# A change to a kernel

A Trainium2 kernel in Tile. Each change is traced through the code before it is run; then its result is given, and at the end why.

## The inputs

From the reference program:

~~~python
D_MODEL = 1024
BATCH = 1
SEQ = 1024
DEPTH = 1
GRID_W = 64
CTX_LEN = 256
D_HYENA = D_MODEL // 2
SHORT_CONV = 3
FILTER_BANDS = 16
FILTER_EMB = 1 + 2 * FILTER_BANDS
FILTER_ORDER = 64
DECAY_TARGET = 1e-2
FAST_DECAY_PCT = 0.3
SLOW_DECAY_PCT = 1.5
HEAD_DIM = 64
D_ATTN = D_MODEL // 2
N_HEADS = D_ATTN // HEAD_DIM
N_KV_HEADS = N_HEADS // 4
GQA_GROUP = N_HEADS // N_KV_HEADS
D_KV = N_KV_HEADS * HEAD_DIM
WINDOW = 128
BLOCK = 128
NB_SIDE = WINDOW // BLOCK
KEYS_PER_BLOCK = (2 * NB_SIDE + 1) * BLOCK
ROPE_BASE = 10000.0
NEG_INF = -1e30
N_BRANCHES = 2
IN_SPLITS = (3 * D_HYENA, 3 * D_HYENA + D_ATTN, 3 * D_HYENA + D_ATTN + D_KV, 3 * D_HYENA + D_ATTN + 2 * D_KV)
IN_COLS = IN_SPLITS[-1] + N_BRANCHES * D_MODEL
N_GROUPS = 4
EXPERTS_PER_GROUP = 4
N_EXPERTS = N_GROUPS * EXPERTS_PER_GROUP
TOP_K = 2
D_EXPERT = D_MODEL // 4
LN_EPS = 1e-5
DEEPNORM_ALPHA = (2.0 * DEPTH) ** 0.25
DEEPNORM_BETA = (8.0 * DEPTH) ** -0.25
~~~

The reference program's inputs, by name, type and shape:

~~~text
x: float32 [1, 1024, 1024]
c: float32 [1, 1024]
ctx: float32 [1, 256, 1024]
c_ctx: float32 [1024]
ada_w: float32 [1, 1024, 6144]
ada_b: float32 [1, 6144]
w_in: float32 [1, 1024, 4352]
hy_conv_w: float32 [1, 3, 1, 1536]
hy_conv_b: float32 [1, 1536]
hy_w1: float32 [1, 33, 64]
hy_b1: float32 [1, 64]
hy_w2: float32 [1, 64, 64]
hy_b2: float32 [1, 64]
hy_w3: float32 [1, 64, 64]
hy_b3: float32 [1, 64]
hy_w4: float32 [1, 64, 1024]
hy_freq: float32 [1, 64]
hy_bias: float32 [1, 512]
attn_sinks: float32 [1, 8]
w_branch_hy: float32 [1, 512, 1024]
w_branch_attn: float32 [1, 512, 1024]
w_out: float32 [1, 1024, 1024]
ln1_g: float32 [1, 1024]
ln1_b: float32 [1, 1024]
w_group: float32 [1, 1024, 4]
b_group: float32 [1, 4]
w_router: float32 [1, 1024, 16]
b_router: float32 [1, 16]
w_gate_e: float32 [1, 16, 1024, 256]
w_up_e: float32 [1, 16, 1024, 256]
w_down_e: float32 [1, 16, 256, 1024]
ln2_g: float32 [1, 1024]
ln2_b: float32 [1, 1024]
~~~

## The kernel

This version passes the check below. Parts that the changes do not touch are left out, as marked.

~~~python
import math
import numpy as np
from contextlib import ExitStack
import concourse.bass as bass
import concourse.tile as tile
from concourse import mybir
F32 = mybir.dt.float32
F32R = mybir.dt.float32r
BF16 = mybir.dt.bfloat16
I32 = mybir.dt.int32
AF = mybir.ActivationFunctionType
OP = mybir.AluOpType
AX = mybir.AxisListType.X
PSUM = bass.MemoryType.PSUM
DRAM = bass.MemoryType.DRAM
P = 128
# ... lines 17 to 19 left out
KD = 8
CTX = 256
DH = 512
NE = 16
DE = 256
# ... lines 25 to 32 stand in the diff
LN2AT = 20
MOD_H = (3, 4, 5)
NOV = 112
NTWO = 9
LN_EPS = 1e-5
# ... lines 38 to 54 left out
def _packed(phi):
# ... lines 56 to 58 left out
    V, Vs, Ha, Hb = (np.zeros((128, 128)) for _ in range(4))
# ... lines 60 to 70 left out
def _constants():
    f32 = np.float32
    c = {}
    fw = np.zeros((7, 128, 2, 3, 128), f32)
    iv = np.zeros((7, 128, 2, 2, 256), f32)
    t = np.arange(128)
    for i, phi in enumerate(LEAF_PHI):
        th = (phi + 2 * PI * t) / 128
        ang = np.outer(t, th)
        for s, m in enumerate((np.cos(ang), np.sin(ang), -np.sin(ang))):
# ... lines 81 to 83 left out
        for s, m in enumerate((np.concatenate([gr, gi], 1), np.concatenate([-gi, gr], 1))):
            iv[i, :, 0, s], iv[i, :, 1, s] = _hl(m)
    c["k_fw"], c["k_iv"] = fw.reshape(7, 128, 768), iv.reshape(7, 128, 1024)
    pf = np.zeros((128, 2, 2, 4, 128), f32)
    pi = np.zeros((128, 2, 2, 256), f32)
    for i, phi in enumerate((0, PI)):
        V, Vs, Ha, Hb, G = _packed(phi)
        for s, m in enumerate((V, Vs, Ha, Hb)):
            pf[:, i, 0, s], pf[:, i, 1, s] = _hl(m)
        G = G / 16
# ... lines 94 to 109 left out
    pair = (np.arange(128) % 64) // 2
    sgn = np.where(np.arange(128) % 2 == 0, -1.0, 1.0)
    c["k_rope"] = np.stack([np.cos(ang).T[pair], np.sin(ang).T[pair] * sgn[:, None]], 1).astype(f32).reshape(128, 2048)
    q, kk = np.arange(128)[:, None], np.arange(128)[None]
    prev, nxt = np.where(kk >= q, 0.0, NEG), np.where(kk <= q, 0.0, NEG)
# ... lines 115 to 126 stand in the diff
    plan[:, 128] = 1e9
    plan[:NOV, 128], plan[:NOV, 129], plan[:NOV, 130] = cj * 128, ce * ROWS_E + cj * 128, ce * 128
    e = np.arange(16)
    tie = 15 - e + 1e6 * (e == 0)
    plan[:, 131:147], plan[:16, 147], plan[:, 148:164], plan[:16, 164] = tie, tie, e, e * 128
    c["k_plan"] = plan
    c["k_iota"] = np.arange(1, 257)[None]
    c["k_small"] = small
    return {k: np.ascontiguousarray(v, f32) for k, v in c.items()}
def _arrays(inp):
# ... lines 137 to 139 left out
    a["ctx"] = g["ctx"][0]
    a["ada_w"] = g["ada_w"][0]
# ... lines 142 to 145 left out
    a["cols"] = np.concatenate(
# ... lines 147 to 149 left out
    a["rows"] = np.stack([g["ln1_g"][0], g["ln1_b"][0], g["ln2_g"][0], g["ln2_b"][0]])
# ... lines 151 to 153 left out
    hw = np.zeros((128, 128 * 3 + 1024), g["hy_w1"].dtype)
    w1 = g["hy_w1"][0]
    hw[:33, :64], hw[33:66, 64:128] = w1, w1
    for i, n in enumerate(("hy_w2", "hy_w3")):
# ... lines 158 to 165 left out
    wr = np.concatenate([g["w_group"][0], g["w_router"][0]], 1)
    a["w_rt"] = wr.reshape(8, 128, 20).transpose(1, 0, 2).reshape(128, 160)
# ... lines 168 to 172 left out
def weave(*streams):
    st = [[g, float(n), 0] for g, n in streams]
    while st:
        st.sort(key=lambda s: s[2] / s[1])
        s = st[0]
        try:
            next(s[0])
            s[2] += 1
        except StopIteration:
            st.remove(s)
def lead(main, fill):
    debt = 0.0
    for want in main:
        debt += want
        while debt > 0:
            c = next(fill, None)
            if c is None:
# ... lines 190 to 192 left out
    run(fill)
def both(a, b, na, nb):
    st = [[a, na, 0], [b, nb, 0]]
    while st:
        st.sort(key=lambda s: s[2] / s[1])
        x = next(st[0][0], None)
        if x is None:
            st.pop(0)
        else:
            st[0][2] += 1
            yield x
def run(g):
    for _ in g:
        pass
class K:
    def __init__(self, tc, A, out, dbg=None):
        self.tc, self.nc, self.A, self.out = tc, tc.nc, A, out
        self.dbg = dbg or {}
    def split(self, hi, lo, src):
        a = self.nc.scalar.activation(hi, src, AF.Copy)
        return a, self.nc.vector.tensor_sub(lo, src, hi.bitcast(F32))
    def mm3(self, ps, whi, wlo, xhi, xlo, first, last):
        mm = self.nc.tensor.matmul
        mm(ps, whi, xhi, start=first, stop=False)
        mm(ps, whi, xlo, start=False, stop=False)
        mm(ps, wlo, xhi, start=False, stop=last)
    def stats(self, pool, src, nm):
        nc = self.nc
        st = pool.tile([P, 2, 6], F32, name="st" + nm, tag="st")
        for h in range(2):
            nc.vector.bn_stats(st[:, h], src[:, h * 512:(h + 1) * 512])
        mv = pool.tile([P, 2], F32, name="mv" + nm, tag="mv")
        nc.vector.bn_aggr(mv, st)
        rs = pool.tile([P, 1], F32, name="rs" + nm, tag="rs")
        self.root = nc.scalar.activation(rs, mv[:, 1:2], AF.Sqrt, bias=self.eps)
        nc.vector.reciprocal(rs, rs)
        return mv[:, 0:1], rs
    def stats_act(self, pool, src, nm):
        nc = self.nc
        junk = pool.tile([P, 1024], F32, name="jk" + nm, tag="jk", bufs=1)
        s = self.sml.tile([P, 4], F32, name="sa" + nm, tag="sa")
        nc.scalar.activation(junk, src, AF.Copy, accum_out=s[:, 0:1])
        nc.vector.tensor_scalar(s[:, 1:2], s[:, 0:1], 1.0 / D, None, op0=OP.mult)
        nc.vector.tensor_scalar(s[:, 2:3], s[:, 0:1], -1.0 / D, None, op0=OP.mult)
        nc.scalar.activation(junk, src, AF.Square, bias=s[:, 2:3], accum_out=s[:, 3:4])
        rs = self.sml.tile([P, 1], F32, name="rs" + nm, tag="rs")
        nc.scalar.activation(rs, s[:, 3:4], AF.Sqrt, bias=self.eps, scale=1.0 / D)
        nc.vector.reciprocal(rs, rs)
        return s[:, 1:2], rs
    def build(self):
        tc, nc, A = self.tc, self.nc, self.A
        with ExitStack() as es:
# ... lines 245 to 254 stand in the diff
            srow = cst.tile([P, 28], F32, name="srow")
            nc.scalar.dma_start(srow, A["srow"].partition_broadcast(P))
            self.rbias, self.sink = srow[:, :20], srow[:, 20:28]
            self.eps = cst.tile([P, 1], F32, name="eps")
            nc.vector.memset(self.eps, LN_EPS)
            self.tri = cst.tile([P, P], BF16, name="tri")
            nc.vector.tensor_copy(self.tri, small[:, 128:256])
            self.ones = cst.tile([P, P], BF16, name="ones")
            nc.vector.memset(self.ones, 1.0)
            self.onec = cst.tile([P, 1], F32, name="onec")
            nc.vector.memset(self.onec, 1.0)
            self.nrm = cst.tile([P, 4], F32, name="nrm")
# ... lines 267 to 275 left out
            self.d_hy = [dt([P, 1024], f"d_hy{i}") for i in range(4)]
            self.d_row = dt([4, 1024], "d_row")
            right = lambda name: tc.tile_pool(name=name, bufs=1, side="right", reuse_waits="tile")
            wes, hes = ExitStack(), ExitStack()
            self.wp = wes.enter_context(tc.tile_pool(name="wp", bufs=2, side="right", reuse_waits="tile"))
# ... lines 281 to 303 stand in the diff
    def phase_start(self):
        tc, nc, A = self.tc, self.nc, self.A
        with ExitStack() as es:
# ... lines 307 to 343 stand in the diff
                    nc.scalar.activation(junk, x, AF.Square, bias=v[:, 1:2], accum_out=v[:, 2:3])
                    nc.scalar.activation(v[:, 3:4], v[:, 2:3], AF.Sqrt, bias=self.eps, scale=1.0 / D)
                    st[t] = v[:, 0:1], v[:, 3:4]
                else:
                    b = sb.tile([P, 2, 6], F32, name="bs", tag="bs")
                    for h in range(2):
                        nc.vector.bn_stats(b[:, h], x[:, h * 512:(h + 1) * 512])
                    v = sb.tile([P, 3], F32, name="vb", tag="vb", bufs=4)
                    nc.vector.bn_aggr(v[:, :2], b)
                    nc.scalar.activation(v[:, 2:3], v[:, 1:2], AF.Sqrt, bias=self.eps)
                    st[t] = v[:, 0:1], v[:, 2:3]
            def stat_b(x, t):
# ... lines 356 to 371 stand in the diff
            def out(k, g, pt):
# ... lines 373 to 379 stand in the diff
                        nc.tensor.transpose(pt[:, o:o + P], cn[i][:, (2 * k + kk) * P:(2 * k + kk + 1) * P], self.ident)
# ... lines 381 to 459 stand in the diff
        t = t[:, :pt.shape[-1]]
        nc.scalar.activation(t, pt, AF.Identity, bias=ad[:, k, c:c + 1], scale=ad[:, 8 + k, c:c + 1])
        if k % 2:
            nc.vector.tensor_copy(hi, t)
        else:
            nc.scalar.activation(hi, pt, AF.Identity, bias=ad[:, k, c:c + 1], scale=ad[:, 8 + k, c:c + 1])
        nc.vector.tensor_sub(lo, t, hi.bitcast(F32))
    def filter_mlp(self, sb, ps):
        nc, A, cols = self.nc, self.A, self.cols
# ... lines 469 to 473 left out
        fr = cols[:, 87:88]
        fb = self.sml.tile([P, 3], F32, name="fb", bufs=1)
        nc.vector.tensor_scalar(fb, cols[:, 84:87], fr, None, op0=OP.mult)
        cur, kk = z, 66
        for l in range(3):
            arg = T(f"arg{l}")
            for h in range(2):
                pt = ps.tile([P, 512], F32, name="pf", tag="fw", bufs=4)
                nc.tensor.matmul(pt, hw[:kk, l * P:(l + 1) * P], cur[:, h * 512:(h + 1) * 512], start=True, stop=True)
                nc.scalar.activation(arg[:, h * 512:(h + 1) * 512], pt, AF.Identity, bias=fb[:, l:l + 1], scale=fr)
# ... lines 484 to 486 left out
            nc.vector.scalar_tensor_tensor(arg, t, -TWO_PI_HI, arg, op0=OP.mult, op1=OP.add)
            nc.vector.scalar_tensor_tensor(arg, t, -TWO_PI_LO, arg, op0=OP.mult, op1=OP.add)
            nc.vector.tensor_scalar(arg, arg, 3.1415925, -3.1415925, op0=OP.min, op1=OP.max)
            cur = sb.tile([P, 1024], F32, name=f"hd{l}", tag="hd", bufs=1)
            nc.scalar.activation(cur, arg, AF.Sin)
# ... lines 492 to 500 stand in the diff
        lo = self.wp.tile([P, 8, P], F32R, name="wl" + nm, tag="wl")
        self.split(hi, lo, raw)
        self.w_ready.append((hi, lo))
    def weights(self):
# ... lines 505 to 518 stand in the diff
            for k in range(KD):
                self.mm3(ps, whi[:, k], wlo[:, k], self.hT[0][k][:, g * 512:(g + 1) * 512],
                         self.hT[1][k][:, g * 512:(g + 1) * 512], k == 0, k == KD - 1)
                if k % 2 and k < KD - 1:
                    yield 1.28
            cb(g, ps)
# ... lines 525 to 542 stand in the diff
            pp = es.enter_context(tc.tile_pool(name="qk_ps", bufs=3, space=PSUM, reuse_waits="tile"))
            rope = sb.tile([P, 2, 1024], F32, name="rope")
            nc.sync.dma_start(rope, A["k_rope"].rearrange("p (s t) -> p s t", s=2))
            swap = [i ^ 1 for i in range(32)]
            def rotate(buf):
                sw = sb.tile([P, 1024], F32, name="sw", tag="sw")
                nc.vector.stream_shuffle(sw, buf[:, :1024], swap)
# ... lines 550 to 559 stand in the diff
                    src = kb[v * 64:(v + 1) * 64]
                    own, hi, lo = slice(v * 64, v * 64 + 64), self.kk[0][v], self.kk[1][v]
# ... lines 562 to 571 stand in the diff
                for i in range(n):
                    nc.tensor.transpose(pt[:, i].rearrange("p v c -> p (v c)"), vb[:, (t0 + i) * P:(t0 + i + 1) * P],
                                        self.ident)
                hi, lo = self.vst[:, t0:t0 + n, :, :64], self.vst[:, t0:t0 + n, :, 64:]
                nc.scalar.activation(hi, pt[:, :n], AF.Copy)
                nc.vector.tensor_sub(lo, pt[:, :n], hi.bitcast(F32))
            cps.close()
            def queries():
                for c in range(4):
                    qb = sb.tile([P, 1024], F32, name=f"qb{c}", tag="qb", bufs=2)
                    yield from self.proj(self.pjp, lambda g, ps: nc.scalar.activation(qb[:, g * 512:(g + 1) * 512], ps, AF.Copy))
                    rotate(qb)
                    for v in range(2):
                        own, oth = slice(v * 64, v * 64 + 64), slice(64 - v * 64, 128 - v * 64)
                        q = self.qs[2 * c + v]
                        nc.scalar.activation(q[own], qb[own], AF.Copy, scale=0.125)
# ... lines 588 to 594 stand in the diff
            acc = T2("ac").rearrange("p a b -> p (a b)")
            c0 = 2048 + i * 512
            nc.gpsimd.memset(acc, 0.0)
            nc.sync.dma_start(acc[0:1], A["ada_b2"][:, i * 512:(i + 1) * 512])
            for k in range(KD):
                w = T2("aw2").rearrange("p a b -> p (a b)")
                nc.sync.dma_start(w, A["ada_w"][k * P:(k + 1) * P, c0:c0 + 512])
                nc.vector.scalar_tensor_tensor(acc, w, self.silc[:, k:k + 1], acc, op0=OP.mult, op1=OP.add)
                yield
            p1 = pp.tile([1, 512], F32, name="p1", **ptag)
            nc.tensor.matmul(p1, self.onec, acc, start=True, stop=True)
            nc.scalar.activation(acc[0:1], p1, AF.Identity, bias=1.0 if i // 2 == 2 else 0.0)
            nc.sync.dma_start(self.d_row[i // 2:i // 2 + 1, i % 2 * 512:i % 2 * 512 + 512], acc[0:1])
            yield
    def conv_all(self, pp, sb):
        nc, A, cols = self.nc, self.A, self.cols
        def conv(j):
# ... lines 612 to 615 left out
            w = [cols[:, 32 + 12 * i + j:33 + 12 * i + j] for i in range(4)]
            def cb(g, ps):
                nc.scalar.activation(u[:, 1 + g * 512:1 + (g + 1) * 512], ps, AF.Copy)
                nc.scalar.activation(o[:, g * 512:(g + 1) * 512], ps, AF.Identity, bias=w[3], scale=w[1])
            yield from self.proj(pp, cb)
# ... lines 621 to 630 left out
    def gates(self, pp, sb, js):
        nc = self.nc
        for j in js:
            def cb(g, ps, j=j):
# ... lines 635 to 637 left out
            yield from self.proj(pp, cb)
    def phase_att(self):
        tc, nc, A = self.tc, self.nc, self.A
        with ExitStack() as es:
            sb = es.enter_context(tc.tile_pool(name="at_sb", bufs=2, reuse_waits="tile"))
            pp = es.enter_context(tc.tile_pool(name="at_ps", bufs=2, space=PSUM, reuse_waits="tile"))
# ... lines 644 to 647 left out
            weave((self.attend(pp, sb, mk), 66), (fill(), 96))
    def attend(self, pp, sb, mk):
        nc = self.nc
        st = {}
        def scores(i):
            c, n = divmod(i, 8)
            k0 = max(n - 1, 0) * P
            W = min(n + 2, 8) * P - k0
            kv = c // 2
            sp = pp.tile([P, 1536], F32, name="sp", tag="sp", bufs=1)
            for a in range(2):
                win = sp[:, 512 - W:512] if a == 0 else sp[:, 1024:1024 + W]
                ctx = sp[:, 512:768] if a == 0 else sp[:, 768:1024]
                q = self.qs[2 * c + a][:, n * P:(n + 1) * P]
                for dst, src in ((win, slice(k0, k0 + W)), (ctx, slice(1024, 1280))):
                    for s in range(2):
                        nc.tensor.matmul(dst, q, self.kk[s][kv][:, src], start=(s == 0), stop=(s == 1))
# ... lines 665 to 668 left out
            for a in range(2):
                src = sp[:, 512 - W:768] if a == 0 else sp[:, 768:1024 + W]
# ... lines 671 to 674 left out
                nc.vector.tensor_tensor_reduce(p[:, a, :T], src, mk[:, o:o + T], 1.0, self.sink[:, h0 + a:h0 + a + 1],
# ... lines 676 to 678 left out
            for a in range(2):
                nc.scalar.activation(p[:, a, :T], p[:, a, :T], AF.Exp, bias=m[:, 2 + a:3 + a], accum_out=m[:, 6 + a:7 + a])
# ... lines 681 to 685 left out
            st[i] = (p, k0, W)
        def values(i):
            c, n = divmod(i, 8)
            kv = c // 2
            p, k0, W = st.pop(i)
# ... lines 691 to 694 left out
            for j0 in range(0, len(ch), 2):
                g = ch[j0:j0 + 2]
                pt = pp.tile([P, 512], F32, name="pt", tag="pt", bufs=2)
                for i2, cc in enumerate(g):
                    for a in range(2):
                        o = i2 * 256 + a * P
                        nc.tensor.transpose(pt[:, o:o + P], p[:, a, cc[a]:cc[a] + P], self.ident)
# ... lines 702 to 704 left out
                nc.scalar.activation(th[:, :N], pt[:, :N], AF.Copy)
                nc.vector.tensor_sub(tl[:, :N], pt[:, :N], th[:, :N].bitcast(F32))
                for i2, cc in enumerate(g):
                    for x in (th, tl):
                        last = j0 + i2 == len(ch) - 1 and x is tl
                        nc.tensor.matmul(po, self.vst[:, cc[2], kv], x[:, i2 * 256:(i2 + 1) * 256], start=first, stop=last)
# ... lines 711 to 713 left out
            nc.scalar.activation(t, po[64:128], AF.Copy)
# ... lines 715 to 724 left out
    def phase_hyena(self, hes, wes, right):
        tc, nc = self.tc, self.nc
        self.pj_bufs = 2
        with ExitStack() as es:
            sb = es.enter_context(tc.tile_pool(name="hy_sb", bufs=2, reuse_waits="tile"))
            pp = es.enter_context(tc.tile_pool(name="hy_ps", bufs=2, space=PSUM, reuse_waits="tile"))
            T2 = lambda n: sb.tile([P, 2, 256], F32, name=n, tag="P2", bufs=6)
            mod = self.mod_rows(pp, T2, dict(tag="fw", bufs=4), MOD_H)
            def main():
# ... lines 734 to 740 left out
                run(mod)
            def fill():
                yield from self.gates(pp, sb, range(16))
                hes.close()
                yh = wes.enter_context(right("yh"))
                self.yh = [[yh.tile([P, 1024], F32R, name=f"yh{s}{k}") for k in range(4)] for s in range(2)]
                with right("ya") as ya:
# ... lines 748 to 750 left out
    def at_branch(self, pp, sb, pool):
        nc = self.nc
        ya = [[pool.tile([P, 1024], F32R, name=f"ya{s}{k}") for k in range(4)] for s in range(2)]
        for k in range(4):
            r = sb.tile([P, 1024], F32, name="yr", **(dict(tag="P4", bufs=6) if k else dict(tag="hd", bufs=1)))
            nc.sync.dma_start(r, self.d_at[k])
            self.split(ya[0][k], ya[1][k], r)
        for j in range(8):
            if j % 2 == 0:
                w = self.weights()
            for h in range(2):
                hs = slice(h * 512, (h + 1) * 512)
                gt = sb.tile([P, 512], F32, name="gt", tag="P2", bufs=6)
                nc.sync.dma_start(gt, self.d_gate[8 + j][:, hs])
                ps = pp.tile([P, 512], F32, name="pb", tag="pj", bufs=2)
                for k in range(4):
                    kk = 4 * (j % 2) + k
                    self.mm3(ps, w[0][:, kk], w[1][:, kk], ya[0][k][:, hs], ya[1][k][:, hs], k == 0, k == 3)
# ... lines 769 to 772 left out
                if j % 2 and h == 0:
                    self.ahead()
                yield 1.28
    def hyena(self, pp, sb):
        nc, A = self.nc, self.A
        T8 = lambda n: sb.tile([P, 8, 256], F32, name=n, tag="P8", bufs=5)
        T4 = lambda n: sb.tile([P, 4, 256], F32, name=n, tag="P4", bufs=6)
        T2 = lambda n: sb.tile([P, 2, 256], F32, name=n, tag="P2", bufs=6)
# ... lines 781 to 790 left out
        def tree_c(T, keep):
            A, ab, cn = T4("A"), T4("ab"), T2("cn")
# ... lines 793 to 795 left out
            m = T2("m")
# ... lines 797 to 802 left out
            add(cn[:, 0], ab[:, 0], ab[:, 1])
            sub(cn[:, 1], ab[:, 0], ab[:, 1])
            return [b[:, 0::2], b[:, 1::2], ab[:, 2:], cn]
# ... lines 806 to 813 left out
        def tree_n2(T, s):
            w = PI / 8 if s == 0 else 5 * PI / 8
            lo, hi = T[:, 2 * s::4], T[:, 2 * s + 1::4]
            a, m = T2("a"), T2("m")
            copy(a[:, 0], hi[:, 1], AF.Copy, scale=-math.sin(w))
            copy(a[:, 1], hi[:, 0], AF.Copy, scale=math.sin(w))
# ... lines 820 to 823 left out
        def dft(F, z):
            h, l = z
            ps = bank("dft")
            for o, terms in ((0, ((0, 0), (2, 1))), (1, ((1, 0), (0, 1)))):
                for i, (f, r) in enumerate(terms):
                    self.mm3(ps[:, o], F[:, 0, f], F[:, 1, f], h[:, r], l[:, r], i == 0, i == 1)
# ... lines 830 to 834 left out
        def load_g(i):
            G = sb.tile([P, 2, 2, 256], F32R, name=f"G{i}", tag="G", bufs=2)
# ... lines 837 to 841 left out
        def prod(ph, pv):
            H = T2("H")
            copy(H, ph, AF.Copy)
            t1, t2, Y = T2("t1"), T2("t2"), T2("Y")
# ... lines 846 to 850 left out
        def inv(i, Y):
            G = load_g(i)
            h, l = Y
            ps = pp.tile([P, 2, 256], F32, name="inv", tag="iv", bufs=2)
            for c in range(2):
                cs = slice(c * P, (c + 1) * P)
                for r in range(2):
                    self.mm3(ps[:, c], h[:, r, cs], l[:, r, cs], G[:, 0, r], G[:, 1, r], r == 0, r == 1)
            return ps
        def combine(pl, mi, w):
            nd, m, e = T4("nd"), T2("cm"), T2("ce")
            mf, ef = m.rearrange("p a b -> p (a b)"), e.rearrange("p a b -> p (a b)")
            copy(m, mi, AF.Copy)
# ... lines 864 to 867 left out
            copy(ev[:, :, 0], mv[:, :, 1], AF.Copy, scale=math.sin(w))
            copy(ev[:, :, 1], mv[:, :, 0], AF.Copy, scale=-math.sin(w))
# ... lines 870 to 874 left out
        def filt(f, st):
            Hp, Hn = T8("Hp"), T8("Hn")
            st.update(Hp=Hp, Hn=Hn)
            w4 = sb.tile([P, 512], F32, name="w4", bufs=1)
            nc.sync.dma_start(w4, A["hyw"][:, 384 + f * 512:896 + f * 512])
            acc = sb.tile([P, 2, 256], F32, name="acc", tag="acc", bufs=1)
            for j in range(8):
                dec, sq = T2("dec"), T2("sq")
# ... lines 883 to 889 left out
                if j == 0:
                    nc.gpsimd.tensor_copy(acc, sq)
                else:
                    nc.gpsimd.tensor_tensor(acc, acc, sq, op=OP.add)
                yield 0.6
            pn = pp.tile([P, 2], F32, name="pn", tag="fw", bufs=4)
            for c in range(2):
                for s in range(2):
                    nc.tensor.matmul(pn[:, c:c + 1], acc[:, s, c * P:(c + 1) * P], self.onec, start=(s == 0), stop=(s == 1))
# ... lines 899 to 902 left out
        def signal(f, st):
# ... lines 904 to 906 left out
            V = st["V"] = T8("V")
            for t in range(0, 8, 2):
                ps = bank("vt")
                for i in range(2):
                    for c in range(2):
                        o = (t + i) * P
                        nc.tensor.transpose(ps[:, i, c * P:(c + 1) * P],
                                            vp[c].rearrange("p a b -> p (a b)")[:, o:o + P], self.ident)
                copy(V[:, t:t + 2], ps, AF.Copy)
            yield 1.0
        def cyclic(st):
            lh = tree_c(st.pop("Hp"), False)
            yield 5.0
            lv = tree_c(st["V"], True)
# ... lines 921 to 940 left out
            Yd = T2("Yd")
            for i in range(2):
                ph = bank("pk")
                for s in range(2):
                    self.mm3(ph[:, s], PF[:, i, 0, 2 + s], PF[:, i, 1, 2 + s], hh[:, i], hl[:, i], True, True)
                H = T2("H")
                copy(H, ph, AF.Copy)
                pv = bank("pk")
                for s in range(2):
                    self.mm3(pv[:, s], PF[:, i, 0, s], PF[:, i, 1, s], vh[:, i], vl[:, i], True, True)
                t = T2("t1")
# ... lines 952 to 958 left out
            for c in range(2):
                cs = slice(c * P, (c + 1) * P)
                for i in range(2):
                    self.mm3(c256[:, c], Yh[:, i, cs], Yl[:, i, cs], PG[:, i, 0], PG[:, i, 1], i == 0, i == 1)
            m, c512 = T2("cm"), T4("c512")
            copy(m, n256, AF.Copy)
            add(c512[:, 0:2], c256, m)
            sub(c512[:, 2:4], c256, m)
            cy = st["cy"] = T8("cy")
# ... lines 968 to 974 left out
        def negacyclic(st):
            Hn, V = st.pop("Hn"), st.pop("V")
# ... lines 977 to 979 left out
            N = st["N"] = []
# ... lines 981 to 996 left out
            N.append(combine(a, b, PI / 8))
# ... lines 998 to 1002 left out
            N.append(combine(a, b, 5 * PI / 8))
# ... lines 1004 to 1045 left out
    def phase_merge(self, wes):
        tc, nc, A = self.tc, self.nc, self.A
        mes = ExitStack()
        if True:
            mp = mes.enter_context(tc.tile_pool(name="mg", bufs=1, reuse_waits="tile"))
            mg = [[mp.tile([P, 1024], F32R, name=f"mg{s}{k}") for k in range(8)] for s in range(2)]
            wo = [[mp.tile([P, 1024], F32R, name=f"wo{s}{k}") for k in range(8)] for s in range(2)]
            with ExitStack() as es:
                sb = es.enter_context(tc.tile_pool(name="m_sb", bufs=2, reuse_waits="tile"))
                pp = es.enter_context(tc.tile_pool(name="m_ps", bufs=2, space=PSUM, reuse_waits="tile"))
# ... lines 1056 to 1085 left out
    def phase_out(self, mg, wo, mes):
        tc, nc, A = self.tc, self.nc, self.A
# ... lines 1088 to 1090 left out
        with ExitStack() as es:
            rp = self.rp = es.enter_context(tc.tile_pool(name="rt", bufs=1, side="right", reuse_waits="tile"))
# ... lines 1093 to 1095 left out
            wo_p = es.enter_context(tc.tile_pool(name="wo", bufs=1, side="right", reuse_waits="tile"))
            sb = es.enter_context(tc.tile_pool(name="o_sb", bufs=2, side="right", reuse_waits="tile"))
            pp = es.enter_context(tc.tile_pool(name="o_ps", bufs=2, space=PSUM, reuse_waits="tile"))
# ... lines 1099 to 1103 left out
            wr = wo_p.tile([P, 8, 20], F32, name="wr")
# ... lines 1105 to 1157 left out
                    pt = pp.tile([P, 4, P], F32, name="pt", tag="pt", bufs=2)
# ... lines 1159 to 1182 left out
            pc = pp.tile([P, 16], F32, name="pc", tag="pr", bufs=2)
# ... lines 1184 to 1189 left out
    def open_moe(self, pp):
        tc, nc, A = self.tc, self.nc, self.A
        es = self.moe_es = ExitStack()
        self.wes2 = ExitStack()
        kp = self.kp = es.enter_context(tc.tile_pool(name="g2", bufs=1, reuse_waits="tile"))
# ... lines 1195 to 1197 left out
        self.e_w = self.wes2.enter_context(tc.tile_pool(name="e_w", bufs=2, reuse_waits="tile"))
# ... lines 1199 to 1210 left out
    def route(self, pp, lg, t0, t1):
        nc, sml = self.nc, self.sml
        G = t1 - t0
# ... lines 1214 to 1272 left out
        d, gs = new([G, 4]), new([G, 1])
# ... lines 1274 to 1283 left out
        nc.vector.scalar_tensor_tensor(s, e, 1.0, gs, op0=OP.add, op1=OP.mult)
# ... lines 1285 to 1369 left out
        tc, nc, A = self.tc, self.nc, self.A
# ... lines 1371 to 1418 left out
    def phase_moe(self):
        tc, nc, A = self.tc, self.nc, self.A
        kp, g2, ew = self.kp, self.g2, self.e_w
        fp = self.moe_es.enter_context(tc.tile_pool(name="ln2", bufs=1, side="right", reuse_waits="tile"))
        self.ln2 = [fp.tile([P, 1024], F32, name=f"ln2{i}") for i in range(2)]
        with self.wes2, ExitStack() as es:
            sb = es.enter_context(tc.tile_pool(name="e_sb", bufs=2, reuse_waits="tile"))
            pp = es.enter_context(tc.tile_pool(name="e_ps", bufs=2, space=PSUM, reuse_waits="tile"))
# ... lines 1427 to 1435 left out
                pi = [pp.tile([P, 2, 16], F32, name=f"pi{o}", tag="pt", bufs=3) for o in range(2)]
# ... lines 1437 to 1444 left out
            def load(e, part=range(3)):
                W.setdefault(e, [])
                r0 = 0
                if e > 0:
                    with tc.issue_after(i_ids.ins):
                        r0 = nc.sync.value_load(self.slot_e[0:1, e:e + 1], min_val=0, max_val=(NE - 1) * P)
                rows = bass.ds(r0, P) if e > 0 else slice(0, P)
                for q in part:
                    rt = ew.tile([P, 2048], F32, name=f"er{q}", tag="er", bufs=3)
                    i = nc.sync.dma_start(rt, A["w_gu"][rows, q * 2048:(q + 1) * 2048] if q < 2 else A["w_dn"][rows, :])
                    if e == 1:
                        after(i, gathers, "the first tokens come first")
                    for h in range(2):
                        hi = ew.tile([P, 1024], F32R, name=f"eh{q}", tag="eh", bufs=12)
                        lo = ew.tile([P, 1024], F32R, name=f"el{q}", tag="el", bufs=12)
                        self.split(hi, lo, rt[:, h * 1024:(h + 1) * 1024])
                        W[e].append((hi, lo))
# ... lines 1462 to 1473 left out
            def turn(x):
                h, l = (sb.tile([P, 8, P], F32R, name=n, tag=n, bufs=3) for n in ("xh", "xl"))
                for k in range(2):
                    pt = pp.tile([P, 4, P], F32, name="pt", tag="pt", bufs=3)
                    for i in range(4):
                        self.turned = nc.tensor.transpose(pt[:, i], x[:, (4 * k + i) * P:(4 * k + i + 1) * P], self.ident)
                    self.done = self.split(h[:, 4 * k:4 * k + 4], l[:, 4 * k:4 * k + 4], pt)
                return h, l
# ... lines 1482 to 1499 left out
                    ps = pp.tile([P, 512], F32, name="py", tag="py", bufs=2)
# ... lines 1501 to 1544 left out
    def final(self):
        tc, nc, A = self.tc, self.nc, self.A
        stt = nc.vector.scalar_tensor_tensor
        with ExitStack() as es:
            sb = es.enter_context(tc.tile_pool(name="f_sb", bufs=2, reuse_waits="tile"))
# ... lines 1550 to 1553 left out
            for t in range(NT):
                r.append(sb.tile([P, 1024], F32, name="r", bufs=8))
                nc.sync.dma_start(r[t], self.d_r[t * P:(t + 1) * P])
            def mean(t):
                junk = sb.tile([P, 1024], F32, name="jm", tag="jk", bufs=2)
                nc.scalar.activation(junk, r[t], AF.Copy, scale=-1.0 / D, accum_out=add[:, t, 0:1])
            def rest(t):
                s = add[:, t]
                junk = sb.tile([P, 1024], F32, name="jv", tag="jk", bufs=2)
# ... lines 1563 to 1573 left out
            def first(t):
                st = sb.tile([P, 2, 6], F32, name="st", bufs=1)
# ... lines 1576 to 1588 left out
def kernel(**inputs):
# ... lines 1590 to 1593 left out
    A = {n: nc.dram_tensor(n, a.shape, mybir.dt.from_np(a.dtype), kind="ExternalInput").ap() for n, a in arrays.items()}
# ... lines 1595 to 1599 left out
~~~

## The check

Each version is built for the chip and then run in the instruction-level simulator with its race detector on. The run must end, and the outputs must be finite and agree with the reference within bounds. A version can fail by a data race, a semaphore race, a deadlock, NaN or inf, wrong values, a read of memory that it has not written, or a refusal by the build. The simulator fills memory that was never written with NaN and refuses most reads of bytes that still belong to an earlier tile. Tile gives a tile its slot at its first write; tiles of one tag take their slots in the order in which the code first writes them, while other ready work may be reordered; a deadlock over slots is found when the kernel is built. The race detector takes semaphore waits and drains, with what follows from them, as order. Queue order serves between TensorE's matmuls and transposes, except in the row-tile case below; on another engine it does not order a compute instruction's write after an earlier compute instruction's read, whatever the distance. It also counts as data races, when nothing orders them, two engines on one PSUM bank and 32-partition quadrant, reads included; two matmuls from different row tiles of one tiling mode into one bank and quadrant; and two Pool instructions in which different Q7 cores both read or both write the same 16 partitions, the cores being counted from each operand's start partition. A wait on an engine's compute instruction covers its earlier compute instructions. Most reads of SBUF or PSUM bytes last written under another tensor's name are refused, padding included.

## Change 1, to the kernel above

~~~diff
--- before.py
+++ after.py
@@ -25,8 +25,6 @@
 ROWS_E = 1024
 PAD_ID = 1024
 FILL = 1.42
-AW = 7
-XB = 8
 MOD_Q = (0, 1, 2)
 MLP = 10.0
 LATE = 4
@@ -115,12 +113,13 @@
     z128 = np.zeros((128, 128))
     masks = np.concatenate([z128, z128, prev, z128, nxt, z128, z128, prev, z128, z128, z128, z128, z128, z128, nxt], 1)
     c["k_mask"] = masks.astype(f32)
-    small = np.zeros((128, 292), f32)
+    small = np.zeros((128, 294), f32)
     small[:, :128] = np.eye(128)
     small[:, 128:256] = (np.arange(128)[:, None] < np.arange(128)[None])
     small[:, 256:272] = np.arange(16) * ROWS_E
     small[:, 272:276] = np.arange(4) - 8
     small[:, 276:292] = (np.arange(128)[:, None] + 128 * (np.arange(16) // 2)[None])
+    small[::32, 292] = small[1::32, 293] = 1.0
     ce, cj = np.arange(NOV) // 7, np.arange(NOV) % 7 + 1
     plan = np.zeros((128, 165), f32)
     plan[ce, np.arange(NOV)] = 1.0
@@ -245,10 +244,10 @@
             cst = es.enter_context(tc.tile_pool(name="cst", bufs=1, reuse_waits="tile"))
             self.dram = es.enter_context(tc.tile_pool(name="dram", bufs=1, space=DRAM, reuse_waits="tile"))
             self.sml = es.enter_context(tc.tile_pool(name="sml", bufs=4, reuse_waits="tile"))
-            small = cst.tile([P, 292], F32, name="small")
+            small = cst.tile([P, 294], F32, name="small")
             nc.scalar.dma_start(small, A["k_small"])
             self.ident = small[:, :128]
-            self.ebase, self.io4, self.tokid = small[:, 256:272], small[:, 272:276], small[:, 276:292]
+            self.ebase, self.io4, self.tokid, self.sel = small[:, 256:272], small[:, 272:276], small[:, 276:292], small[:, 292:294]
             cols = cst.tile([P, 16 + 16 + 48 + 4 + 4], F32, name="cols")
             nc.scalar.dma_start(cols, A["cols"])
             self.cols = cols
@@ -281,23 +280,22 @@
             wi, wb = A["w_in"], A["w_br"]
             order = [16, 17, 12, 13, 14, 15] + [j + c for c in range(4) for j in (4, 8, 0)] + list(range(18, 34))
             self.w_list = [(wi[j], f"i{j}") for j in order] + [(wb[j], f"b{j}") for j in range(8)]
-            self.w_ready, self.pj_bufs = [], None
+            self.w_ready, self.pj_bufs = [], 4
             hp = hes.enter_context(right("hT"))
             self.hT = [[hp.tile([P, 1024], F32R, name=f"hT{s}{k}") for k in range(KD)] for s in range(2)]
             cps = ExitStack()
             cp = cps.enter_context(right("cT"))
             self.cT = [[cp.tile([P, 2, 256], F32R, name=f"cT{s}{k}") for k in range(4)] for s in range(2)]
             pjs = ExitStack()
-            self.pjp = pjs.enter_context(tc.tile_pool(name="pjp", bufs=3, space=PSUM, reuse_waits="tile"))
-            kvs = ExitStack()
-            self.kvp = kvs.enter_context(tc.tile_pool(name="kvp", bufs=1, reuse_waits="tile"))
-            self.phase_start()
+            self.pjp = pjs.enter_context(tc.tile_pool(name="pjp", bufs=4, space=PSUM, reuse_waits="tile"))
+            self.kvp = cps.enter_context(tc.tile_pool(name="kvp", bufs=2, side="right", reuse_waits="tile"))
+            kb, vb = self.phase_start()
             with tc.tile_pool(name="att", bufs=1, reuse_waits="tile") as at:
                 self.att_tiles(at)
-                self.phase_qkv(cps)
+                self.phase_qkv(cps, kb, vb)
                 pjs.close()
+                self.pj_bufs = None
                 self.phase_att()
-            kvs.close()
             self.phase_hyena(hes, wes, right)
             self.phase_merge(wes)
             self.phase_moe()
@@ -307,37 +305,40 @@
             sb = es.enter_context(tc.tile_pool(name="st_sb", bufs=2, reuse_waits="tile"))
             ps = es.enter_context(tc.tile_pool(name="st_ps", bufs=2, space=PSUM, reuse_waits="tile"))
             cols = self.cols
-            def rows(src, t, nm):
-                x = sb.tile([P, 1024], F32, name=f"{nm}{t}", tag="x", bufs=XB)
-                nc.sync.dma_start(x, src[t * P:(t + 1) * P])
-                return x
             silc = self.silc = self.sml.tile([P, 8], F32, name="silc", bufs=1)
-            s2 = sb.tile([P, 8, 2], F32, name="s2", bufs=1)
+            s2 = sb.tile([P, 8, 32], F32, name="s2", bufs=1)
             ad = sb.tile([P, 16, 2], F32, name="ad", bufs=1)
             bias = sb.tile([P, 16, 2], F32, name="adb", bufs=1)
-            aw, xn, cn = {}, {}, {}
+            aw, xn, cn, pm, mrow, st = {}, {}, {}, {}, {}, {}
             def fetch(i):
+                w = aw[i] = sb.tile([P, 8, 512], F32, name=f"aw{i}", tag="aw", bufs=3)
                 for j in range(2):
-                    w = aw[i, j] = sb.tile([P, 8, 256], F32, name=f"aw{i}{j}", tag="aw", bufs=AW)
                     c0 = j * 1024 + i * 256
-                    for h in range(2 if (i, j) == (0, 0) else 1):
-                        r = slice(h * 512, (h + 1) * 512) if (i, j) == (0, 0) else slice(0, 1024)
-                        nc.sync.dma_start(w[:, r.start // P:r.stop // P],
-                                          A["ada_w"][r, c0:c0 + 256].rearrange("(k p) c -> p k c", p=P))
-            mrow = {}
-            def part(i, j):
-                if j == 0:
-                    mrow[i] = sb.tile([2, 2, 256], F32, name="mrow", tag="mrow", bufs=1)
-                pm = pms[i, j] = ps.tile([2, 256], F32, name=f"pm{j}", tag=f"pm{j}", bufs=1)
-                for k in range(KD):
-                    nc.tensor.matmul(pm, s2[:, k], aw[i, j][:, k], start=(k == 0), stop=(k == KD - 1))
-            pms = {}
-            def row(i, j):
-                nc.scalar.activation(mrow[i][:, j], pms.pop((i, j)), AF.Copy)
-            st = {}
-            def stat_a(x, t):
+                    nc.sync.dma_start(w[:, :, j * 256:(j + 1) * 256],
+                                      A["ada_w"][:, c0:c0 + 256].rearrange("(k p) c -> p k c", p=P))
+            def load(t):
+                xn[t] = sb.tile([P, 1024], F32, name=f"x{t}", tag="x", bufs=8)
+                nc.sync.dma_start(xn[t], A["x"][t * P:(t + 1) * P])
+            def part(i):
+                pm[i] = ps.tile([P, 512], F32, name="pm", tag="pm", bufs=1)
+                for r in range(2):
+                    for j in range(4):
+                        k = 4 * r + j
+                        nc.tensor.matmul(pm[i][32 * j:32 * j + 32], s2[:, k], aw[i][:, k], start=(r == 0), stop=(r == 1))
+                mrow[i] = sb.tile([P, 512], F32, name="mrow", tag="mrow", bufs=2)
+                nc.scalar.activation(mrow[i], pm.pop(i), AF.Copy)
+            def turned(i):
+                pc = ps.tile([P, 2, 2, 2], F32, name="pc", tag="pc", bufs=1)
+                for j in range(2):
+                    for h in range(2):
+                        o = j * 256 + h * P
+                        nc.tensor.matmul(pc[:, j, h], mrow[i][:, o:o + P], self.sel, start=True, stop=True)
+                for j in range(2):
+                    o = slice(8 * j + 2 * i, 8 * j + 2 * i + 2)
+                    nc.vector.tensor_add(ad[:, o], pc[:, j], bias[:, o])
+            def stat_a(x, t, junk=None):
                 if t % 2:
-                    junk = self.kvp.tile([P, 1280], F32, name="jk", tag="kvb")[:, :1024]
+                    junk = jk if junk is None else junk
                     v = sb.tile([P, 4], F32, name="va", tag="va", bufs=4)
                     nc.scalar.activation(junk, x, AF.Copy, scale=1.0 / D, accum_out=v[:, 0:1])
                     nc.vector.tensor_scalar(v[:, 1:2], v[:, 0:1], -1.0, None, op0=OP.mult)
@@ -356,16 +357,8 @@
                 mu, sd = st[t]
                 nc.vector.reciprocal(sd, sd)
                 nc.vector.tensor_scalar(x, x, mu, sd, op0=OP.subtract, op1=OP.mult)
-            def turned(i):
-                pc = self.pjp.tile([P, 2, 2, 2], F32, name="pc", tag="pj", bufs=3)
-                for j in range(2):
-                    for h in range(2):
-                        nc.tensor.transpose(pc[:, j, h], mrow[i][:, j, h * P:(h + 1) * P], self.ident[:2, :2])
-                for j in range(2):
-                    o = slice(8 * j + 2 * i, 8 * j + 2 * i + 2)
-                    nc.vector.tensor_add(ad[:, o], pc[:, j], bias[:, o])
             def block(k, g):
-                pt = ps.tile([P, 512], F32, name="pt", tag="pt", bufs=3)
+                pt = ps.tile([P, 512], F32, name="pt", tag="pt", bufs=2)
                 for i in range(4):
                     nc.tensor.transpose(pt[:, i * P:(i + 1) * P], xn[4 * g + i][:, k * P:(k + 1) * P], self.ident)
                 return pt
@@ -373,7 +366,7 @@
                 gs = slice(g * 512, (g + 1) * 512)
                 self.mod_split(sb, pt, ad, k, 0, self.hT[0][k][:, gs], self.hT[1][k][:, gs])
             def context(k):
-                pt = ps.tile([P, 512], F32, name="pt", tag="pt", bufs=3)
+                pt = ps.tile([P, 512], F32, name="pt", tag="pt", bufs=2)
                 for kk in range(2):
                     for i in range(2):
                         o = kk * 256 + i * P
@@ -381,79 +374,106 @@
                 for kk in range(2):
                     self.mod_split(sb, pt[:, kk * 256:(kk + 1) * 256], ad, 2 * k + kk, 1,
                                    self.cT[0][k][:, kk], self.cT[1][k][:, kk])
-            def load(t):
-                xn[t] = rows(A["x"], t, "x")
+            acc, w, todo = {}, [], []
+            def kv(n):
+                for _ in range(n):
+                    k, g = todo.pop(0)
+                    gs = slice(g * 512, (g + 1) * 512)
+                    for j in range(2):
+                        if k == 0:
+                            acc[j, g] = self.pjp.tile([P, 512], F32, name=f"kv{j}", tag="pj", bufs=4)
+                        self.mm3(acc[j, g], w[j][0][:, k], w[j][1][:, k], self.hT[0][k][:, gs], self.hT[1][k][:, gs],
+                                 k == 0, k == KD - 1)
+            def turn(q, g):
+                pt = [block(k, g) for k in (2 * q, 2 * q + 1)]
+                def then():
+                    for k in range(2):
+                        out(2 * q + k, g, pt[k])
+                        todo.append((2 * q + k, g))
+                return then
             with tc.manual_schedule():
-                fetch(0)
-                fetch(1)
                 for t in range(4):
                     load(t)
-                fetch(2)
-                fetch(3)
-                nc.scalar.activation(s2, cols[:, :16].rearrange("p (k c) -> p k c", c=2), AF.Silu)
+                fetch(0)
+                wv, jk = (self.kvp.tile([P, 1280], F32, name=n, tag="kvb") for n in ("wv", "jk"))
+                jk = jk[:, :1024]
+                later = [self.ahead(True), self.ahead(True, wv)]
+                for t in range(4, 8):
+                    load(t)
+                for i in range(1, 3):
+                    fetch(i)
+                nc.vector.memset(s2, 0.0)
+                nc.scalar.activation(s2[:, :, :2], cols[:, :16].rearrange("p (k c) -> p k c", c=2), AF.Silu)
                 warm = sb.tile([P, 1], F32, name="warm", bufs=1)
                 nc.scalar.activation(warm, self.eps, AF.Sqrt)
                 nc.vector.tensor_copy(silc, s2[:, :, 0])
                 for c in range(2):
                     nc.vector.tensor_copy(bias[:, :8, c], cols[:, 16:24])
                     nc.vector.tensor_scalar(bias[:, 8:, c], cols[:, 24:32], 1.0, None, op0=OP.add)
-                for t in range(4, 6):
-                    load(t)
-                w = self.ahead(later=True)
-                for t in range(6, 8):
-                    load(t)
-                part(0, 0)
-                row(0, 0)
-                part(0, 1)
-                row(0, 1)
-                part(1, 0)
                 stat_a(xn[0], 0)
                 stat_a(xn[1], 1)
                 stat_b(xn[0], 0)
-                turned(0)
-                row(1, 0)
                 stat_a(xn[2], 2)
                 stat_b(xn[1], 1)
-                part(1, 1)
                 stat_a(xn[3], 3)
                 stat_b(xn[2], 2)
                 stat_b(xn[3], 3)
-                row(1, 1)
-                turned(1)
-                part(2, 0)
-                pt = [block(k, 0) for k in range(2)]
-                for k in range(2):
-                    out(k, 0, pt[k])
-                pt = [block(k, 0) for k in range(2, 4)]
-                part(2, 1)
-                row(2, 0)
-                for k in range(2, 4):
-                    out(k, 0, pt[k - 2])
-                row(2, 1)
-                pt = [block(k, 0) for k in range(4, 6)]
-                turned(2)
-                part(3, 0)
-                for k in range(4, 6):
-                    out(k, 0, pt[k - 4])
-                part(3, 1)
-                row(3, 0)
-                run(w)
-                pt = [block(k, 0) for k in range(6, 8)]
-                row(3, 1)
-                turned(3)
-                for k in range(6, 8):
-                    out(k, 0, pt[k - 6])
-            for t in range(4, 8):
-                stat_a(xn[t], 2 * t)
-                stat_b(xn[t], 2 * t)
-            for k in range(KD):
-                out(k, 1, block(k, 1))
-            for t in range(2):
-                cn[t] = rows(A["ctx"], t, "c")
-                stat_a(cn[t], 2 * t)
-                stat_b(cn[t], 2 * t)
-            for k in range(4):
-                context(k)
+                part(0)
+                fetch(3)
+                turned(0)
+                turn(0, 0)()
+                for x in later:
+                    run(x)
+                    w.append(self.w_ready.pop(0))
+                stat_a(xn[4], 4)
+                stat_a(xn[5], 5)
+                stat_b(xn[4], 4)
+                stat_a(xn[6], 6)
+                stat_b(xn[5], 5)
+                stat_a(xn[7], 7)
+                stat_b(xn[6], 6)
+                stat_b(xn[7], 7)
+                kv(2)
+                turn(0, 1)()
+                for q in range(1, 4):
+                    kv(1)
+                    part(q)
+                    if q == 1:
+                        cx = sb.tile([P, 8, 512], F32, name="cx", tag="aw", bufs=3)
+                        for t in range(2):
+                            cn[t] = cx[:, 2 * t:2 * t + 2].rearrange("p a b -> p (a b)")
+                            nc.sync.dma_start(cn[t], A["ctx"][t * P:(t + 1) * P])
+                    kv(1)
+                    turned(q)
+                    then = turn(q, 0)
+                    if q > 1:
+                        kv(1)
+                    then()
+                    if q == 3:
+                        for t in range(2):
+                            stat_a(cn[t], t, cx[:, 4:6].rearrange("p a b -> p (a b)"))
+                            stat_b(cn[t], t)
+                    if q > 1:
+                        kv(1)
+                    turn(q, 1)()
+                kv(2)
+                context(0)
+                kv(2)
+                context(1)
+                kb, vb = (self.kvp.tile([P, 1280], F32, name=n, tag="kvb") for n in ("kb", "vb"))
+                for g in range(2):
+                    for j, b in enumerate((kb, vb)):
+                        nc.scalar.activation(b[:, g * 512:(g + 1) * 512], acc[j, g], AF.Copy)
+                    context(2 + g)
+            for j, b in enumerate((kb, vb)):
+                pc = self.pjp.tile([P, 512], F32, name="pjc", tag="pj", bufs=4)
+                for k in range(KD):
+                    self.mm3(pc[:, :256], w[j][0][:, k], w[j][1][:, k], self.cT[0][k // 2][:, k % 2],
+                             self.cT[1][k // 2][:, k % 2], k == 0, k == KD - 1)
+                nc.scalar.activation(b[:, 1024:], pc[:, :256], AF.Copy)
+                if j == 0:
+                    self.ahead()
+            return kb, vb
     def mod_split(self, sb, pt, ad, k, c, hi, lo):
         nc = self.nc
         t = sb.tile([P, 512], F32, name="hm", tag="hm", bufs=3)
@@ -492,9 +512,12 @@
             kk = P
             yield MLP
         self.hd = cur
-    def load_w(self, src, nm):
+    def load_w(self, src, nm, raw=None):
         nc = self.nc
-        raw = self.wp.tile([P, 8, P], F32, name="wr" + nm, tag="wr", bufs=1)
+        if raw is None:
+            raw = self.wp.tile([P, 8, P], F32, name="wr" + nm, tag="wr", bufs=1)
+        else:
+            raw = raw[:, :1024].rearrange("p (k c) -> p k c", k=8)
         nc.sync.dma_start(raw, src.rearrange("p (k c) -> p k c", k=8))
         yield
         hi = self.wp.tile([P, 8, P], F32R, name="wh" + nm, tag="wh")
@@ -505,14 +528,14 @@
         if not self.w_ready:
             self.ahead()
         return self.w_ready.pop(0)
-    def ahead(self, later=False):
+    def ahead(self, later=False, raw=None):
         if self.w_list:
-            w = self.load_w(*self.w_list.pop(0))
+            w = self.load_w(*self.w_list.pop(0), raw)
             next(w)
             if later:
                 return w
             run(w)
-    def proj(self, pp, cb, ctx=None):
+    def proj(self, pp, cb):
         whi, wlo = self.weights()
         for g in range(2):
             ps = pp.tile([P, 512], F32, name="pj", tag="pj", bufs=self.pj_bufs)
@@ -525,18 +548,11 @@
             if g == 0:
                 self.ahead()
             yield 1.28
-        if ctx is not None:
-            ps = pp.tile([P, 512], F32, name="pjc", tag="pj", bufs=self.pj_bufs)
-            for k in range(KD):
-                self.mm3(ps[:, :256], whi[:, k], wlo[:, k], self.cT[0][k // 2][:, k % 2], self.cT[1][k // 2][:, k % 2],
-                         k == 0, k == KD - 1)
-            ctx(ps[:, :256])
-            yield 2.56
     def att_tiles(self, at):
         self.kk = [[at.tile([P, 1280], F32R, name=f"kk{s}{v}") for v in range(2)] for s in range(2)]
         self.vst = at.tile([P, 10, 2, P], F32R, name="vst")
         self.qs = [at.tile([P, 1024], F32R, name=f"qs{h}") for h in range(8)]
-    def phase_qkv(self, cps):
+    def phase_qkv(self, cps, kb, vb):
         tc, nc, A = self.tc, self.nc, self.A
         with ExitStack() as es:
             sb = es.enter_context(tc.tile_pool(name="qk_sb", bufs=1, reuse_waits="tile"))
@@ -550,10 +566,6 @@
                 nc.vector.tensor_mul(buf[:, :1024], buf[:, :1024], rope[:, 0])
                 nc.vector.tensor_mul(sw, sw, rope[:, 1])
                 nc.vector.tensor_add(buf[:, :1024], buf[:, :1024], sw)
-            kb = self.kvp.tile([P, 1280], F32, name="kb", tag="kvb")
-            run(self.proj(self.pjp,
-                          lambda g, ps: nc.scalar.activation(kb[:, g * 512:(g + 1) * 512], ps, AF.Copy),
-                          lambda ps: nc.scalar.activation(kb[:, 1024:], ps, AF.Copy)))
             rotate(kb)
             for v in range(2):
                 for o in range(2):
@@ -562,10 +574,6 @@
                     dst = own if o == 0 else slice(64 - v * 64, 128 - v * 64)
                     nc.scalar.activation(hi[dst], src, AF.Copy)
                     nc.vector.tensor_sub(lo[dst], src, hi[own].bitcast(F32))
-            vb = self.kvp.tile([P, 1280], F32, name="vb", tag="kvb")
-            run(self.proj(self.pjp,
-                          lambda g, ps: nc.scalar.activation(vb[:, g * 512:(g + 1) * 512], ps, AF.Copy),
-                          lambda ps: nc.scalar.activation(vb[:, 1024:], ps, AF.Copy)))
             for t0 in range(0, 10, 4):
                 n = min(4, 10 - t0)
                 pt = pp.tile([P, 4, 2, 64], F32, name="vtp", tag="pt", bufs=2)
@@ -588,7 +596,7 @@
                         nc.vector.scalar_tensor_tensor(q[oth], qb[own], 0.125, q[own].bitcast(F32), op0=OP.mult,
                                                        op1=OP.subtract)
             T2 = lambda n: sb.tile([P, 2, 256], F32, name=n, tag="mr", bufs=5)
-            weave((queries(), 32), (self.mod_rows(self.pjp, T2, dict(tag="pj", bufs=3), MOD_Q), 1 + 9 * len(MOD_Q)))
+            weave((queries(), 32), (self.mod_rows(self.pjp, T2, dict(tag="pj", bufs=4), MOD_Q), 1 + 9 * len(MOD_Q)))
     def mod_rows(self, pp, T2, ptag, parts):
         nc, A = self.nc, self.A
         for i in parts:
~~~

### Trace

1. Hunks in order.
   - Constants `AW`, `XB` go.
   - `small` grows from 292 to 294 columns, with ones at rows 0,32,64,96 of column 292 and rows 1,33,65,97 of 293. `self.sel` views them.
   - `build`: `pj_bufs` is 4, `pjp` has 4 bufs, `kvp` moves to the right side inside `cps` with 2 bufs, and `kb, vb` come from `phase_start`.
   - `phase_start`: `s2` widens to [128,8,32]; `aw` becomes 3 tiles of 16 KiB; `part` writes four 32-partition slices of one bank `pm`; `mrow` is [128,512] with 2 bufs; `turned` multiplies by `sel`; `pt` drops to 2 bufs; `kv`, `turn` and a new order arrive.
   - `load_w`/`ahead` take an outside `raw`. `proj` loses `ctx`. `phase_qkv` loses both projections. `mod_rows` uses tag `pj` with bufs=4.

2. Constants and names. `AW` and `XB` are used in print only by removed lines. `sel` comes from the same `small` tile, filled by `nc.scalar.dma_start(small, A["k_small"])`, and the host array is 294 wide as well. Closed.

3. PSUM banks. During `phase_start`: pj 4, pm 1, pc 1, pt 2, which is 8 of 8. During `phase_qkv`: pj 4 plus pt 2, which is 6. `pjs.close()` precedes the attention pool, and `pj_bufs = None` then returns the default of 2 of `at_ps`, as before.

4. Is `part` legal? Each matmul has lhsT `s2[:, k]` of [128,32], rhs `aw[i][:, k]` of [128,512], and output partitions 32j to 32j+31. The Trainium skill (TensorE) takes the column tile from the output's start partition, at 0/32/64/96. N=512 fp32 fills one bank. K is 128, so there is a single row tile; different column tiles may share a bank on disjoint partitions. Operands are plain fp32 on both sides.

5. Does one start flag erase another's partial sum? Order for r=0: j=0..3 with start=True on quadrants 0,1,2,3. For r=1: j=0..3 with start=False. The skill's PSUM page says a start clears the bank times the quadrants written, so quadrant 1's start leaves quadrant 0's bits alone. Quadrant j ends with the terms k=j and k=4+j. All 8 k are covered once.

6. Are unused rows of `pm` finite? `nc.vector.memset(s2, 0.0)` precedes the Silu write of `s2[:, :, :2]`, so columns 2..31 are 0 and rows 32j+2.. of `pm` are 0. These are different engines on one tile, which Tile orders. `mrow` is then written in all 128 partitions.

7. `turned(i)`: `mrow[:, o:o+P].T @ sel` gives [128,2]; column c sums rows 32j+c over j. That is the full product for condition c. For i=3, j=1, h=1: o=384, ada column 1024+768+128, destination ad index 8+6+1=15. Correct. The four starts in bank `pc` clear only bits, and none accumulates. Bias is written before the first `turned`.

8. `aw` slots: aw0, aw1, aw2 fill the three; `fetch(3)` follows `part(0)` and reuses slot 0. `cx` follows `part(1)` and reuses slot 1. PE reaches parts 0 and 1 without needing anything queued behind those sync DMAs: x0..x7, both weights, aw1 and aw2 are all issued earlier. No cycle. `cn[0]`, `cn[1]` and the junk occupy rows 0:2, 2:4, 4:6 of `cx`, disjoint; the junk is written by ACT and never read.

9. `kvb` slots: first writes go wv (DMA), jk (`stat_a(xn[1],1)`), kb, vb. wv is last read by its split, before `kv(2)`; jk is last touched by `stat_a(xn[7],7)`. kb and vb are first written after all `kv` calls, j=0 before j=1 in each g. Nothing uses wv or jk afterwards: the context stats get the `cx` junk. Closed.

10. Weights: `wh`/`wl` have two slots, held by `w[0]`, `w[1]` (i16, i17). A third is requested by `self.ahead()` only after pc's j=0 matmuls, the last readers of `w[0]`. The fourth comes in `proj` at g==0, after the readers of `w[1]`. `w_ready` is emptied by both pops, so queries receive i12 first. Closed.

11. `kv` queue by hand: after `turn(0,0)` the list is (0,0),(1,0) and `kv(2)` empties it. `turn(0,1)` adds two, taken at q=1. At q=1 four are added: (2,0),(3,0),(2,1),(3,1). At q=2 the two `kv` before `turn` take (2,0),(3,0), the later ones (2,1),(3,1); then (4,*),(5,*) remain. q=3 takes those four, leaving (6,0),(7,0),(6,1),(7,1), drained by two `kv(2)`. No pop from an empty list; each g gets k=0 first and k=7 last. The four accumulators are four banks, so their starts do not interfere. `pjc` reuses acc[0,0] and acc[1,0] after their copies.

12. Is `ad` ready for each `out`? `turn(q,g)` uses k=2q,2q+1, filled by `turned(q)` before it. `turn(0,1)` follows `stat_b` for x4..x7. `pt`: each `turn` allocates two, and its `then` runs before the next pair. `context` needs all chunks and comes last; cT chunks 0..7 are written before `pc` reads them. kb and vb get columns 0:1024 and 1024:1280, all 1280.

13. SBUF bytes. Right side: wp 20480, hT 65536, cT 16384, kvp 10240 = 112640. Start: x 32768, aw 49152, s2 1024, mrow 4096, hm 6144, small ones 672: 93856; total 206496. The passing code's same phase: 99040+5120+102400=206560. qkv now: att 63488, qk_sb 30720, right 112640 = 206848, which is 288 above the passing peak, plus 8 wider `small`. Printed constants add about 2.2 KiB under about 208 KiB, leaving about 3.9 KiB for `sml`. Lines of `sml` are left out, so the total cannot be completed. A slight risk remains.

14. Pool order: `kvp` sits on top of cT in `cps` and closes before it. kb and vb are consumed by rotate and transposes before `cps.close()`. The left side loses `kvs` evenly.

15. Forecast: no fault follows from the printed lines. The riskiest new access is the four-slice accumulation in bank `pm`, closed by the per-quadrant zero region and the zeroing of `s2`. The tight SBUF total is the main remainder.

Verdict before the run: it passes the check (chance of passing: 79 in 100).

### Result

The version passed the check. It also gave the right result on a Trainium2 chip.

## Why change 1 passed

A near version was refused by the build:

~~~text
ValueError: Not enough space for pool "at_sb" with 49.90625 kb per partition, max_allocated=0 in MemoryType.SB. There was 47.4375 kb per partition left
  Pool allocated at kernel.py:649
  line 1604, in kernel: K(tc, A, out).build()
  line 243, in build: with ExitStack() as es:
~~~

From that version to this one:

~~~diff
--- before.py
+++ after.py
@@ -289,6 +289,5 @@
             pjs = ExitStack()
             self.pjp = pjs.enter_context(tc.tile_pool(name="pjp", bufs=4, space=PSUM, reuse_waits="tile"))
-            kvs = ExitStack()
-            self.kvp = kvs.enter_context(tc.tile_pool(name="kvp", bufs=2, reuse_waits="tile"))
+            self.kvp = cps.enter_context(tc.tile_pool(name="kvp", bufs=2, side="right", reuse_waits="tile"))
             kb, vb = self.phase_start()
             with tc.tile_pool(name="att", bufs=1, reuse_waits="tile") as at:
@@ -296,6 +295,6 @@
                 self.phase_qkv(cps, kb, vb)
                 pjs.close()
+                self.pj_bufs = None
                 self.phase_att()
-            kvs.close()
             self.phase_hyena(hes, wes, right)
             self.phase_merge(wes)
@@ -340,5 +339,5 @@
             def stat_a(x, t, junk=None):
                 if t % 2:
-                    junk = self.hT[1][6 + t // 2 % 2].bitcast(F32) if junk is None else junk
+                    junk = jk if junk is None else junk
                     v = sb.tile([P, 4], F32, name="va", tag="va", bufs=4)
                     nc.scalar.activation(junk, x, AF.Copy, scale=1.0 / D, accum_out=v[:, 0:1])
@@ -397,5 +396,7 @@
                     load(t)
                 fetch(0)
-                later = [self.ahead(True), self.ahead(True, self.kvp.tile([P, 1280], F32, name="wv", tag="kvb"))]
+                wv, jk = (self.kvp.tile([P, 1280], F32, name=n, tag="kvb") for n in ("wv", "jk"))
+                jk = jk[:, :1024]
+                later = [self.ahead(True), self.ahead(True, wv)]
                 for t in range(4, 8):
                     load(t)
~~~

The near version ran out of SBUF space when `phase_att` opened `at_sb`. The near version kept `kvp` on the left in its own `kvs`, closed only after `self.phase_att()`. With `bufs=2` and [P, 1280] F32 tiles it held 10 KiB per partition through attention, where neither `kb` nor `vb` is still needed. The message gives 49.90625 kb wanted and 47.4375 left, 2.46875 short.

The passing version has `self.kvp = cps.enter_context(... bufs=2, side="right" ...)`, and `cps.close()` in `phase_qkv` comes after the transposes of `vb` and before attention. That returns the 10 KiB: 57.4375 kb would be free, 7.53125 to spare. The older kernel also held `kvp` through attention, but with `bufs=1`. At 5 KiB it left about 52.4 kb, enough. The rule, that all pools open together must fit, comes from the message; the lifetimes come from the code.

The near version also lacked `self.pj_bufs = None` before attention. With `sp` at three banks, `pt` at two and `pj` at four, these nine banks alone would exceed the eight of the Trainium skill's PSUM page. This was not run, since the SBUF refusal came first; the `fill` lines are left out.

The new quadrant accumulation in `pm` holds because a start clears only the quadrants it writes.

The trace in hindsight. The forecast was right. Steps 5 and 6 decided the arithmetic of `pm`, and step 11 the `kv` queue; both recount correctly. Step 14 saw that `kvp` closes inside `cps`, and step 3 that `pj_bufs` returns to its default, but neither tied this to the space of `phase_att`. Step 13 summed start and qkv only; its 93856, 206496, 206560 and 206848 recount exactly with tiles padded to 32 bytes. Two small figures in step 13 are off: padded to 32 bytes, `small` takes 1184 bytes at 292 and at 294 columns alike, so it does not grow by 8, and about 6,000 less the 2272 bytes of printed constants leaves about 3.6 KiB, not 3.9. Step 13 rested on left-out lines of `sml`; the successful build settles that doubt.

To carry over. When a change adds a buffer to a pool, list every later phase that opens while that pool is still open and compare space there, not only in the phase that uses the buffer; then find the close that ends its life.
